# A change to a kernel

A Trainium2 kernel in Tile. Each change is traced through the code before it is run; then its result is given, and at the end why.

## The inputs

From the reference program:

~~~python
D_MODEL = 1024
BATCH = 1
SEQ = 256
DEPTH = 1
MEM_LEN = 256
CHUNK = 64
ML_HEADS = 4
ML_DV = D_MODEL // ML_HEADS
ML_DQK = ML_DV // 2
ML_QK_W = ML_HEADS * ML_DQK
ML_V_W = ML_HEADS * ML_DV
GDN_DK = 128
GDN_DV = 128
GDN_QK_HEADS = D_MODEL // GDN_DK
GDN_V_HEADS = 2 * GDN_QK_HEADS
GDN_QK_W = GDN_QK_HEADS * GDN_DK
GDN_V_W = GDN_V_HEADS * GDN_DV
GDN_CONV_CH = 2 * GDN_QK_W + GDN_V_W
CONV_K = 4
XA_HEADS = 4
XA_DH = D_MODEL // XA_HEADS
N_EXPERTS = 32
TOP_K = 4
D_EXPERT = D_MODEL
SWIGLU_LIMIT = 7.0
SWIGLU_ALPHA = 1.702
MOE_BLOCK = 256
DN_ALPHA = (2 * DEPTH) ** 0.25
DN_BETA = (8 * DEPTH) ** -0.25
LN_EPS = 1e-5
RMS_EPS = 1e-6
IN_SPLITS = (ML_QK_W, ML_QK_W, ML_V_W, ML_V_W, 2 * ML_HEADS,
             GDN_CONV_CH, GDN_V_W, GDN_V_HEADS, GDN_V_HEADS, D_MODEL, D_MODEL)
IN_W = sum(IN_SPLITS)
kernel_name = 'hybrid_mlstm_gdn_xattn_moe_deepnorm'
~~~

The reference program's inputs, by name, type and shape:

~~~text
x: float32 [1, 256, 1024]
mem: float32 [1, 256, 1024]
ln_in_g: float32 [1024]
ln_in_b: float32 [1024]
w_in: float32 [1, 1024, 11304]
ml_gate_bias: float32 [1, 8]
ml_norm_g: float32 [1, 1024]
gdn_conv_w: float32 [1, 4, 4096]
gdn_a_log: float32 [1, 16]
gdn_dt_bias: float32 [1, 16]
gdn_norm_g: float32 [1, 128]
w_branch_ml: float32 [1, 1024, 1024]
w_branch_gdn: float32 [1, 2048, 1024]
w_mix_out: float32 [1, 1024, 1024]
ln1_g: float32 [1, 1024]
ln1_b: float32 [1, 1024]
xa_wq: float32 [1, 1024, 1024]
xa_wk: float32 [1, 1024, 1024]
xa_wv: float32 [1, 1024, 1024]
xa_wo: float32 [1, 1024, 1024]
ln2_g: float32 [1, 1024]
ln2_b: float32 [1, 1024]
w_router: float32 [1, 1024, 32]
b_router: float32 [1, 32]
w_gu: float32 [1, 32, 1024, 2048]
b_gu: float32 [1, 32, 2048]
w_dn: float32 [1, 32, 1024, 1024]
b_dn: float32 [1, 32, 1024]
ln3_g: float32 [1, 1024]
ln3_b: float32 [1, 1024]
~~~

## The kernel

This version passes the check below. Parts that the changes do not touch are left out, as marked.

~~~python
from contextlib import ExitStack
import concourse.bass as bass
import concourse.tile as tile
from concourse import mybir
from concourse._compat import with_exitstack
F32 = mybir.dt.float32
F32R = mybir.dt.float32r
BF16 = mybir.dt.bfloat16
I32 = mybir.dt.int32
U32 = mybir.dt.uint32
AF = mybir.ActivationFunctionType
OP = mybir.AluOpType
AX = mybir.AxisListType
PSUM = bass.MemoryType.PSUM
DRAM = bass.MemoryType.DRAM
S = 256
D = 1024
KT = 8
CH = 64
NCH = S // CH
HQ = 8
HV = 16
MH = 4
NE = 32
# ... lines 25 to 31 stand in the diff
MQ0, MK0, MV0, MO0, MIF0 = 0, 512, 1024, 2048, 3072
CV0, GZ0, GA0, GM0, GG0 = 3080, 7176, 9224, 9256, 10280
class Block:
    def __init__(self, w2d, r0, c0, x, tm=False, first=True, last=True, evac=None, before=None, after=None):
        self.w2d, self.r0, self.c0, self.x, self.tm = w2d, r0, c0, x, tm
        self.first, self.last, self.evac, self.before, self.after = first, last, evac, before, after
        self.ps = None
@with_exitstack
def tile_layer(ctx: ExitStack, tc: tile.TileContext, A, out, stop=None):
    nc = tc.nc
    x2 = A["x"][0]
    mem2 = A["mem"][0]
    w_in = A["w_in"][0]
    ctx.enter_context(tc.manual_schedule())
    const = ctx.enter_context(tc.tile_pool(name="const", bufs=1))
    keep = ctx.enter_context(tc.tile_pool(name="keep", bufs=1))
    dram = ctx.enter_context(tc.tile_pool(name="dram", bufs=1, space=DRAM))
    pctx = ctx.enter_context(ExitStack())
    psum = pctx.enter_context(tc.tile_pool(name="psum", bufs=1, space=PSUM))
# ... lines 51 to 58 stand in the diff
    def ps_proj(name):
        return psum.tile([128, 512], F32, name=name, tag="pp", bufs=3)
    def ps_misc(name):
        return psum.tile([128, 512], F32, name=name, tag="pt", bufs=5)
    def a1(shape, dt, name):
        return act1.tile(shape, dt, name=name, tag="a1")
    def a2(shape, dt, name):
        return act2.tile(shape, dt, name=name, tag="a2")
    def t2(shape, name, dt=F32):
        return tmp.tile(shape, dt, name=name, tag="t2")
    def bcast_row(dst, ap1d):
        nc.gpsimd.dma_start(dst, bass.AP(tensor=ap1d.tensor, offset=ap1d.offset, ap=[[0, 128], [1, D]]))
    def dump(t):
        nc.sync.dma_start(out[0].rearrange("(t p) d -> p t d", p=128), t)
    blocks = []
    sides = []
    def load(b):
        b.raw = wpool.tile([128, KT, 256], F32, name="w_raw", tag="w_raw", bufs=2)
        for kh in range(2):
            r0 = b.r0 + kh * 512
            nc.sync.dma_start(b.raw[:, 4 * kh:4 * kh + 4],
                              b.w2d[r0:r0 + 512, b.c0:b.c0 + 256].rearrange("(k p) c -> p k c", p=128))
        b.hi, b.lo = [], []
    def split_part(b, c):
        if b.tm:
# ... lines 84 to 91 stand in the diff
        b.lo.append(lo)
    def half(b, c):
        xh, xl = b.x
        if b.ps is None:
            if b.last:
                b.ps = ps_proj("ps_proj").rearrange("p (c t) -> p c t", c=2)
            else:
                b.ps = [ps_proj("ps_proj0")[:, :256], ps_proj("ps_proj1")[:, :256]]
        cs = slice(c * 128, (c + 1) * 128)
        o = b.ps[c] if isinstance(b.ps, list) else b.ps[:, c]
        for k in range(KT):
            st, sp = b.first and k == 0, b.last and k == KT - 1
            if b.tm:
                wh, wl = b.hi[k // 4][:, k % 4], b.lo[k // 4][:, k % 4]
                nc.tensor.matmul(o, xh[:, k, cs], wh, start=st, stop=False, skip_group_check=True)
                nc.tensor.matmul(o, xh[:, k, cs], wl, start=False, stop=False, skip_group_check=True)
                nc.tensor.matmul(o, xl[:, k, cs], wh, start=False, stop=sp, skip_group_check=True)
            else:
                wh, wl = b.hi[c][:, k], b.lo[c][:, k]
                nc.tensor.matmul(o, wh, xh[:, k], start=st, stop=False, skip_group_check=True)
                nc.tensor.matmul(o, wh, xl[:, k], start=False, stop=False, skip_group_check=True)
                nc.tensor.matmul(o, wl, xh[:, k], start=False, stop=sp, skip_group_check=True)
# ... lines 114 to 119 left out
    def drain(g):
        if g in sides:
            for _ in g:
# ... lines 123 to 131 left out
    def run_blocks(seq, ahead=()):
# ... lines 133 to 136 left out
        for i, b in enumerate(seq):
            for c in range(2):
                if c == 0:
# ... lines 140 to 143 left out
                    while len(b.hi) < 2:
                        split_part(b, len(b.hi))
                nb = get(i + 1)
                if nb is not None and len(nb.hi) == c:
                    split_part(nb, c)
                if c == 0 and b.before:
                    b.before()
# ... lines 151 to 160 left out
    def evac_now(gen):
        for _ in gen:
            pass
    ident = const.tile([128, 128], F32, name="ident")
    imj = const.tile([128, 128], F32, name="imj")
    nc.gpsimd.iota(imj, pattern=[[1, 128]], base=0, channel_multiplier=-1, allow_small_or_imprecise_dtypes=True)
    nc.vector.tensor_scalar(ident, imj, 0.0, None, op0=OP.is_equal)
    ones = const.tile([128, 128], F32, name="ones")
    nc.vector.memset(ones, 1.0)
# ... lines 170 to 173 left out
    mt = a1([128, 2, D], F32, "mem_t")
    for t in range(2):
        nc.sync.dma_start(mt[:, t], mem2[t * 128:(t + 1) * 128])
    hres = keep.tile([128, 2, D], F32, name="hres")
    gb_in = a2([128, 2, D], F32, "ln_in_gb")
    bcast_row(gb_in[:, 0], A["ln_in_g"])
    bcast_row(gb_in[:, 1], A["ln_in_b"])
    def ln_norm(gb, mv, split_t=False):
        sd = sm.tile([128, 2], F32, name="ln_sd")
        nc.scalar.activation(sd, mv[:, :, 1], AF.Sqrt, bias=eps_ln)
        rs = sm.tile([128, 2], F32, name="ln_rs")
        nc.vector.reciprocal(rs, sd)
        for t in range(2):
            nc.vector.scalar_tensor_tensor(hres[:, t], hres[:, t], mv[:, t, 0:1], gb[:, 0], op0=OP.subtract, op1=OP.mult)
            nc.vector.scalar_tensor_tensor(hres[:, t], hres[:, t], rs[:, t:t + 1], gb[:, 1], op0=OP.mult, op1=OP.add)
            yield
    def transpose_split(src, hi, lo):
        for kp in range(KT // 2):
            ps = ps_misc("ps_tr").rearrange("p (k t) -> p k t", k=2)
            for k in range(2):
                for t in range(2):
                    nc.tensor.transpose(ps[:, k, t * 128:(t + 1) * 128],
                                        src[:, t, (2 * kp + k) * 128:(2 * kp + k + 1) * 128], ident)
            nc.scalar.copy(hi[:, 2 * kp:2 * kp + 2], ps)
            nc.vector.tensor_sub(lo[:, 2 * kp:2 * kp + 2], ps, hi[:, 2 * kp:2 * kp + 2])
            yield
    def small_params():
# ... lines 201 to 207 left out
        def col(dst, ap, off, n, step):
            nc.gpsimd.dma_start(dst, bass.AP(tensor=ap.tensor, offset=ap.offset + off, ap=[[step, n], [1, 1]]))
        col(rb[0:4, 0:1], A["ml_gate_bias"], 0, 4, 1)
        col(rb[64:68, 0:1], A["ml_gate_bias"], 4, 4, 1)
        for par in range(2):
            col(rb[96 + 8 * par:104 + 8 * par, 0:1], A["gdn_dt_bias"], par, 8, 2)
            col(rb[96 + 8 * par:104 + 8 * par, 1:2], A["gdn_a_log"], par, 8, 2)
        P["cw_r"] = t2([128, 128], "cw_r")
        nc.gpsimd.dma_start(P["cw_r"], A["gdn_conv_w"][0].rearrange("j (t c) -> (j t) c", c=128))
        P["ng_r"] = t2([9, 128], "ng_r")
        nc.gpsimd.dma_start(P["ng_r"][0:8], A["ml_norm_g"][0].rearrange("(t c) -> t c", c=128))
        nc.gpsimd.dma_start(P["ng_r"][8:9], A["gdn_norm_g"])
# ... lines 220 to 226 left out
    nc.vector.tensor_scalar(mask128, imj, 0.0, NEG, op0=OP.is_lt, op1=OP.mult)
    mask_t = mk_pool.tile([128, CH], F32, name="mask_t")
    mask_n = mk_pool.tile([128, CH], F32, name="mask_n")
    for par in range(2):
        q = slice(par * 64, par * 64 + 64)
        nc.vector.tensor_scalar(mask_t[q], imj[q, par * 64:par * 64 + 64], 0.0, NEG, op0=OP.is_lt, op1=OP.mult)
        nc.vector.tensor_scalar(mask_n[q], imj[q, par * 64:par * 64 + 64], 0.0, NEG, op0=OP.is_ge, op1=OP.mult)
    sel_m = mk_pool.tile([MH, MH, 128], F32, name="sel_m")
    nc.vector.tensor_copy(sel_m, ident[:MH, :MH][:, :, None].to_broadcast([MH, MH, 128]))
    sel_p = a2([16, HQ, 2, 64], F32, "sel_p")
    r16 = mk_pool.tile([16, 2, HQ], F32, name="r16")
    nc.vector.tensor_copy(r16, ident[:16, :16].rearrange("r (p h) -> r p h", p=2))
# ... lines 239 to 258 left out
    C = {}
    def gen_ln_in():
        st = sm.tile([128, 2, 2, 6], F32, name="ln_st0")
        mv = sm.tile([128, 2, 2], F32, name="ln_mv0")
        for t in range(2):
            for i in range(2):
                nc.vector.bn_stats(st[:, t, i], hres[:, t, i * 512:(i + 1) * 512])
# ... lines 266 to 268 left out
        yield from transpose_split(hres, hT_hi, hT_lo)
    def ev_xk(u):
        def f(ps):
            nc.scalar.copy(kT_sp[:, 2 * u:2 * u + 2], ps)
# ... lines 273 to 277 left out
    def gen_rows():
        fac = mk_pool.tile([128, 1], F32, name="fac")
        nc.scalar.activation(fac, P["rb"][:, 1:2], AF.Exp)
        nc.vector.tensor_scalar(fac, fac, -1.0, None, op0=OP.mult)
        rb = P["rb"]
        nc.scalar.copy(wsm_hi, wsm)
        nc.vector.tensor_sub(wsm_lo, wsm, wsm_hi)
        pv = ps_misc("ps_vec")
        nc.tensor.transpose(pv[:, 0:128], P["cw_r"], ident)
        nc.tensor.transpose(pv[:, 128:137], P["ng_r"], ident[:9, :9])
# ... lines 288 to 292 left out
        ps = ps_misc("ps_small")
# ... lines 294 to 365 left out
    def gen_decay():
# ... lines 367 to 371 left out
        for hp in range(4):
# ... lines 373 to 377 left out
            gc = gcol[:, :, 0, hs].rearrange("p c h -> p h c")
# ... lines 379 to 404 left out
    def ev_k(u, is_q):
        def f(ps):
# ... lines 407 to 430 left out
            for hh in range(2):
# ... lines 432 to 434 left out
                for c in range(NCH):
                    nc.scalar.activation(kdt[g][:, h0 + hh, c], pk[:, c], AF.Copy,
                                         scale=C["edec"][:, c, 2 * u + hh:2 * u + hh + 1])
# ... lines 438 to 460 left out
    def gen_inv():
# ... lines 462 to 469 left out
        am, xm, t1, xmt = inv1[:, 0], inv1[:, 1], inv2[:, 0], inv2[:, 1]
# ... lines 471 to 474 left out
        for _ in range(4):
# ... lines 476 to 499 left out
        for _ in range(IY):
            yield
        for hf in range(2):
# ... lines 503 to 512 left out
            for par in range(2):
                p0 = par * 64
                py = ps_misc("ps_y").rearrange("p (m i) -> p m i", i=32)
# ... lines 516 to 539 left out
    def gen_scan():
# ... lines 541 to 544 left out
        for c in range(NCH):
            V = {}
            def key_state(g):
# ... lines 548 to 553 left out
                t1 = t2([128, 4, 128], "sc_t")
# ... lines 555 to 632 left out
    M = {}
    def ev_mqk(u):
        def f(ps):
            if "qk" not in M:
                M["qk"] = a1([128, 2, MH, S], F32, "mqk")
            nc.scalar.activation(M["qk"][:, u // 2, 2 * (u % 2):2 * (u % 2) + 2], ps, AF.Copy,
                                 scale=1.0 if u < 2 else 128.0 ** -0.5)
# ... lines 640 to 650 left out
    def gen_mlstm():
# ... lines 652 to 655 left out
        def scores(hd):
            pa = ps_misc("ps_crow")
            nc.tensor.matmul(pa[:, :S], sel_m[:, hd], mc, start=True, stop=True)
            pb = ps_misc("ps_ms")
# ... lines 660 to 669 left out
        def values(hd):
# ... lines 671 to 683 left out
            for t in range(2):
                nc.scalar.activation(hm[:, t, hd * 256:(hd + 1) * 256], pn[:, t], AF.Copy, scale=v4[:, 0, hd, t:t + 1])
            jk = t2([128, 256], "ml_j")
            for t in range(2):
                nc.scalar.activation(jk, hm[:, t, hd * 256:(hd + 1) * 256], AF.Square, accum_out=v4[:, 1, hd, t:t + 1])
# ... lines 689 to 696 left out
        nc.scalar.activation(v4[:, 2], v4[:, 1], AF.Sqrt, bias=eps_rms, scale=1.0 / 256.0)
        nc.vector.reciprocal(v4[:, 2], v4[:, 2])
        for hd in range(MH):
            for t in range(2):
                hh = hm[:, t, hd * 256:(hd + 1) * 256]
                nc.vector.tensor_scalar(hh, hh, v4[:, 2, hd, t:t + 1], None, op0=OP.mult)
# ... lines 703 to 710 left out
    def ev_mo(u):
        def f(ps):
            drain(M["gen"])
            if "hT" not in M:
                M["hT"] = (a1([128, KT, S], F32R, "hmT_hi"), a1([128, KT, S], F32R, "hmT_lo"))
            hi, lo = M["hT"]
# ... lines 717 to 721 left out
            for k in range(2):
                for t in range(2):
                    nc.tensor.transpose(p[:, k, t * 128:(t + 1) * 128],
                                        hm[:, t, (2 * u + k) * 128:(2 * u + k + 1) * 128], ident)
            for k in range(2):
                nc.vector.scalar_tensor_tensor(sg[:, k], p[:, k], ng[:, 2 * u + k:2 * u + k + 1], sg[:, k],
                                               op0=OP.mult, op1=OP.mult)
            ks = slice(2 * u, 2 * u + 2)
            nc.scalar.copy(hi[:, ks], sg)
            nc.vector.tensor_sub(lo[:, ks], sg, hi[:, ks])
# ... lines 732 to 739 left out
    og = []
    def ev_gz(u):
        def f(ps):
            drain(C["scan"])
            if len(og) <= u // 4:
                og.append((a2([128, KT, S], F32R, f"og_hi{u // 4}"), a2([128, KT, S], F32R, f"og_lo{u // 4}")))
            sg = t2([128, 2, S], "gate_s")
            nc.scalar.activation(sg, ps, AF.Silu)
            hi, lo = og[u // 4]
            ks = slice(2 * (u % 4), 2 * (u % 4) + 2)
            nc.vector.tensor_mul(sg, sg, C["oT"][u // 4][:, ks])
            yield
            nc.scalar.copy(hi[:, ks], sg)
            nc.vector.tensor_sub(lo[:, ks], sg, hi[:, ks])
# ... lines 754 to 763 left out
    def ev_yg(u):
        def f(ps):
# ... lines 766 to 768 left out
            ks = slice(2 * u, 2 * u + 2)
# ... lines 770 to 772 left out
            nc.scalar.copy(mT[0][:, ks], sg)
# ... lines 774 to 778 left out
    def ev_res(which, u):
        def f(ps):
# ... lines 781 to 783 left out
            cs = slice(u * 256, (u + 1) * 256)
            nc.vector.scalar_tensor_tensor(hres[:, :, cs], hres[:, :, cs], ALPHA, ps, op0=OP.mult, op1=OP.add)
            for t in range(2):
                nc.vector.bn_stats(st[:, t, u], hres[:, t, cs])
# ... lines 788 to 794 left out
    wbm, wbg = A["w_branch_ml"][0], A["w_branch_gdn"][0]
    seq = [Block(A["xa_wk"][0], 0, u * 256, (memT_hi, memT_lo), evac=ev_xk(u)) for u in range(4)]
    conv = []
    for u, is_q in ((0, 1), (1, 1), (0, 0), (2, 1), (1, 0), (3, 1), (2, 0), (3, 0)):
        conv.append(Block(w_in, 0, CV0 + (0 if is_q else 1024) + u * 256, xh, evac=ev_k(u, bool(is_q))))
# ... lines 800 to 815 left out
    mix = [Block(A["w_mix_out"][0], 0, u * 256, None, tm=True, evac=ev_res(1, u)) for u in range(4)]
    load(seq[0])
    for t in range(2):
        nc.sync.dma_start(hres[:, t], x2[t * 128:(t + 1) * 128])
    for _ in transpose_split(mt, memT_hi, memT_lo):
# ... lines 821 to 827 left out
    conv[0].before = None
    def start_kk():
        def g():
            yield from gen_kk()
            yield from gen_inv()
            while C.get("v_done", 0) < HQ:
# ... lines 834 to 836 left out
    conv[10].before = start_kk
    def start_decay():
        spawn(gen_decay())
    conv[5].before = start_decay
# ... lines 841 to 849 left out
    for b in yml:
        b.x = M["hT"]
# ... lines 852 to 855 left out
    for u in range(4):
        br[3 * u + 1].x = og[0]
        br[3 * u + 2].x = og[1]
# ... lines 859 to 863 left out
    XA = {}
    def gen_mem2():
        mt2 = a1([128, 2, D], F32, "mem_t2")
        nc.gpsimd.dma_start(mt2, mem2.rearrange("(t p) d -> p t d", p=128))
        XA["m_hi"] = a1([128, KT, S], F32R, "memT2_hi")
        XA["m_lo"] = a1([128, KT, S], F32R, "memT2_lo")
        gb1 = XA["gb1"] = a1([128, 2, D], F32, "ln1_gb")
        bcast_row(gb1[:, 0], A["ln1_g"])
        bcast_row(gb1[:, 1], A["ln1_b"])
        for _ in range(3):
            yield
        yield from transpose_split(mt2, XA["m_hi"], XA["m_lo"])
    g_mem = spawn(gen_mem2())
    xv_b = [Block(A["xa_wv"][0], 0, u * 256, None, tm=True) for u in range(4)]
    xq_b = [Block(A["xa_wq"][0], 0, u * 256, None) for u in range(4)]
    wo_b = [Block(A["xa_wo"][0], 0, u * 256, None, tm=True, evac=ev_res(2, u)) for u in range(4)]
    run_blocks(mix, xv_b[:2])
    drain(g_mem)
    for g in list(sides):
        drain(g)
    for b in xv_b:
# ... lines 885 to 892 stand in the diff
    def load_expert_tile():
        n = W["n"]
        if n >= NE * 12:
# ... lines 896 to 905 stand in the diff
            k = i - 8
            nc.sync.dma_start(w.rearrange("p (k c) -> p k c", k=2),
                              A["w_dn"][0, e, k * 256:(k + 1) * 256, :].rearrange("(k p) c -> p k c", p=128))
        W["t"][e, i] = w
    wr = late.tile([128, KT, NE], F32, name="wr")
    nc.gpsimd.dma_start(wr, A["w_router"][0].rearrange("(k p) e -> p k e", p=128))
    br = late.tile([128, 1], F32, name="br")
    nc.gpsimd.memset(br, 0.0)
    nc.gpsimd.dma_start(br[0:NE], A["b_router"].rearrange("o e -> e o"))
    bgu = late.tile([128, 512], F32, name="bgu")
    for g in range(4):
        nc.gpsimd.dma_start(bgu[g * 32:(g + 1) * 32], A["b_gu"][0, :, g * 512:(g + 1) * 512])
    bdn = late.tile([64, 512], F32, name="bdn")
    for g in range(2):
        nc.gpsimd.dma_start(bdn[g * 32:(g + 1) * 32], A["b_dn"][0, :, g * 512:(g + 1) * 512])
    io32 = late.tile([128, NE], F32, name="io32")
    nc.gpsimd.iota(io32, pattern=[[1, NE]], base=0, channel_multiplier=0, allow_small_or_imprecise_dtypes=True)
    io64 = late.tile([128, CAP], F32, name="io64")
    nc.gpsimd.iota(io64, pattern=[[1, CAP]], base=0, channel_multiplier=0, allow_small_or_imprecise_dtypes=True)
    tri = late.tile([128, 128], BF16, name="tri")
    nc.vector.tensor_scalar(tri, imj, 0.0, None, op0=OP.is_gt)
    ones_b = late.tile([128, 128], BF16, name="ones_b")
    nc.vector.memset(ones_b, 1.0)
    g2r = late.tile([16, 128], F32, name="g2r")
    nc.gpsimd.dma_start(g2r[0:8], A["ln2_g"].rearrange("o (k p) -> (o k) p", p=128))
    nc.gpsimd.dma_start(g2r[8:16], A["ln2_b"].rearrange("o (k p) -> (o k) p", p=128))
    def gen_ln1():
        yield from ln_norm(XA["gb1"], LN[1][1])
        XA["h_hi"] = a1([128, KT, S], F32R, "h1T_hi")
        XA["h_lo"] = a1([128, KT, S], F32R, "h1T_lo")
# ... lines 936 to 944 stand in the diff
                XA["v"] = a1([128, 2, D], F32, "xv")
            nc.scalar.copy(XA["v"][:, :, u * 256:(u + 1) * 256], ps)
            return
            yield
        return f
    def attention(hd, q):
        kT = XA["kT"]
        if "o" not in XA:
            XA["o"] = (ax([128, KT, S], F32R, "xoT_hi"), ax([128, KT, S], F32R, "xoT_lo"))
        pss = ps_misc("ps_xs").rearrange("p (t m) -> p t m", t=2)
        pb = t2([128, 2, S], "x_p")
# ... lines 956 to 961 left out
        for t in range(2):
            nc.scalar.activation(pb[:, t], pss[:, t], AF.Exp, bias=v4[:, t, 0:1], accum_out=v4[:, t, 1:2])
        nc.vector.reciprocal(v4[:, :, 2], v4[:, :, 1])
        for t in range(2):
            nc.vector.tensor_scalar(pb[:, t], pb[:, t], v4[:, t, 2:3], None, op0=OP.mult)
        yield
        ppt = ps_misc("ps_xpt").rearrange("p (m t) -> p m t", m=2)
        for m in range(2):
            for t in range(2):
                nc.tensor.transpose(ppt[:, m, t * 128:(t + 1) * 128], pb[:, t, m * 128:(m + 1) * 128], ident)
        pT = t2([128, 2, S], "x_pT")
        nc.scalar.copy(pT, ppt)
        yield
        po = ps_misc("ps_xo").rearrange("p (d t) -> p d t", d=2)
        for d in range(2):
            for m in range(2):
                c0 = hd * 256 + d * 128
                nc.tensor.matmul(po[:, d], XA["v"][:, m, c0:c0 + 128], pT[:, m], start=m == 0, stop=m == 1)
        ks = slice(2 * hd, 2 * hd + 2)
        nc.scalar.copy(XA["o"][0][:, ks], po)
        nc.vector.tensor_sub(XA["o"][1][:, ks], po, XA["o"][0][:, ks])
    def ev_xq(u):
        def f(ps):
            q = t2([128, 2, S], "x_q")
            nc.scalar.activation(q, ps, AF.Copy, scale=1.0 / 16.0)
            yield
            yield from attention(u, q)
        return f
    for u in range(4):
        xv_b[u].evac = ev_xv(u)
        xq_b[u].evac = ev_xq(u)
# ... lines 993 to 1000 stand in the diff
    for g in list(sides):
        drain(g)
    for b in xq_b:
        b.x = (XA["h_hi"], XA["h_lo"])
    run_blocks(xq_b, xv_b[3:] + wo_b[:1])
    run_blocks(xv_b[3:], wo_b[:2])
    for g in list(sides):
        drain(g)
    for b in wo_b:
        b.x = XA["o"]
    while W["n"] < RING1:
        load_expert_tile()
# ... lines 1013 to 1053 stand in the diff
        nc.tensor.matmul(pl[g * 32:(g + 1) * 32, :S], wr[:, k], h2T[:, k], start=k < 4, stop=k >= 4)
    lgT = sm.tile([128, S], F32, name="lgT", bufs=1)
    nc.vector.tensor_scalar(lgT, pl[:, :S], br, None, op0=OP.add)
# ... lines 1057 to 1071 stand in the diff
        return psum.tile([128, 512], F32, name=name, tag="px", bufs=2)
    def ps_gu(name):
        return psum.tile([128, 512], F32, name=name, tag="pgu", bufs=2)
    pacc = [[psum.tile([128, 512], F32, name=f"pacc{t}{n}") for n in range(2)] for t in range(2)]
    lg = moe.tile([128, 2, NE], F32, name="lg")
    nc.vector.tensor_reduce(lg, pl2.rearrange("p t g e -> p t e g"), axis=AX.X, op=OP.add)
    top = moe.tile([128, 2, 8], F32, name="top")
    tix = moe.tile([128, 2, 8], U32, name="tix")
    for t in range(2):
        nc.vector.max(top[:, t], lg[:, t])
        nc.vector.max_index(tix[:, t], top[:, t], lg[:, t])
    tif = moe.tile([128, 2, 8], F32, name="tif")
    nc.vector.tensor_copy(tif, tix)
    oh4 = moe.tile([128, 2, 4, NE], F32, name="oh4")
    for t in range(2):
        nc.vector.tensor_tensor(oh4[:, t], io32[:, None, :].to_broadcast([128, 4, NE]),
                                tif[:, t, 0:4][:, :, None].to_broadcast([128, 4, NE]), op=OP.is_equal)
    rtd = moe.tile([128, 2, NE], F32, name="rtd")
    nc.vector.tensor_reduce(rtd, oh4.rearrange("p t k e -> p t e k"), axis=AX.X, op=OP.add)
    rtb = moe.tile([128, 2, NE], BF16, name="rtb")
    nc.vector.tensor_copy(rtb, rtd)
    pp = ps_x("ps_pos")[:, :3 * NE].rearrange("p (t e) -> p t e", t=3)
    nc.tensor.matmul(pp[:, 0], tri, rtb[:, 0], start=True, stop=True)
    nc.tensor.matmul(pp[:, 1], ones_b, rtb[:, 0], start=True, stop=False)
    nc.tensor.matmul(pp[:, 1], tri, rtb[:, 1], start=False, stop=True)
    nc.tensor.matmul(pp[:, 2], ones_b, rtb[:, 0], start=True, stop=False)
    nc.tensor.matmul(pp[:, 2], ones_b, rtb[:, 1], start=False, stop=True)
# ... lines 1099 to 1106 stand in the diff
        oh = mt2.tile([128, 2, EB, CAP], F32, name="oh", tag="oh", bufs=2)
        for t in range(2):
            nc.vector.tensor_tensor(oh[:, t], io64[:, None, :].to_broadcast([128, EB, CAP]),
                                    pos[:, t, b * EB:(b + 1) * EB][:, :, None].to_broadcast([128, EB, CAP]),
                                    op=OP.is_equal)
        xg = mt2.tile([128, KT, EB, CAP], F32, name="xg", tag="xg", bufs=2)
        for kp in range(2):
            ps = ps_x("ps_xg").rearrange("p (k e) -> p k e", k=4)
# ... lines 1115 to 1126 stand in the diff
    nc.scalar.activation(w4, w4, AF.Exp)
    nc.vector.tensor_reduce(wsum[:, :, 0], w4, axis=AX.X, op=OP.add)
    nc.vector.reciprocal(wsum[:, :, 1], wsum[:, :, 0])
    nc.vector.tensor_mul(w4, w4, wsum[:, :, 1:2].to_broadcast([128, 2, 4]))
    for t in range(2):
        nc.vector.tensor_mul(oh4[:, t], oh4[:, t], w4[:, t][:, :, None].to_broadcast([128, 4, NE]))
    gate = moe.tile([128, 2, NE], F32, name="gate")
    nc.vector.tensor_reduce(gate, oh4.rearrange("p t k e -> p t e k"), axis=AX.X, op=OP.add)
    ov = moe.tile([128, NE], F32, name="ov")
    nc.vector.tensor_scalar(ov, cnt, float(CAP), None, op0=OP.is_gt)
    zr32 = moe.tile([128, NE], F32, name="zr32")
    nc.vector.memset(zr32, 0.0)
    rank = moe.tile([128, NE], F32, name="rank")
    nc.vector.tensor_tensor_scan(rank, zr32, ov, 0.0, op0=OP.add, op1=OP.add)
    nov = moe.tile([1, 1], I32, name="nov")
# ... lines 1142 to 1152 stand in the diff
        nc.vector.tensor_copy(g2, gate[:, :, None, :].to_broadcast([128, 2, 2, NE]))
        for t in range(2):
            nc.tensor.transpose(pgt[:64, t * 128:(t + 1) * 128], g2[:, t].rearrange("p a e -> p (a e)"), ident)
# ... lines 1156 to 1166 stand in the diff
        sg = m2([128, 512], "sw_s")
        nc.scalar.activation(sg, g, AF.Sigmoid, scale=1.702)
        u = m2([128, 512], "sw_u")
        nc.vector.tensor_scalar(u, pu, 7.0, -7.0, op0=OP.min, op1=OP.max)
        nc.vector.scalar_tensor_tensor(g, u, 1.0, g, op0=OP.add, op1=OP.mult)
        nc.vector.tensor_mul(g, g, sg)
        return g
    def combine(e, ct, y):
# ... lines 1175 to 1189 stand in the diff
        pg = ps_gu("ps_g")
        pu = ps_gu("ps_u")
        for i, w in enumerate((pg, pu)):
            for n in range(2):
                g = 2 * i + n
                nc.tensor.matmul(w[n * 64:n * 64 + 64],
                                 ident[g * 32:(g + 1) * 32, g * 32 + e:g * 32 + e + 1].to_broadcast([NE, CAP]),
                                 bgu[g * 32:(g + 1) * 32], start=True, stop=False,
                                 tile_position=(g * 32, n * 64))
        for k in range(KT):
            for w, c0 in ((pg, 0), (pu, D)):
                for n in range(2):
                    nc.tensor.matmul(w[n * 64:n * 64 + 64], xg[:, k, ei], wt[e, k][:, c0 + n * 512:c0 + (n + 1) * 512],
                                     start=False, stop=k == KT - 1)
# ... lines 1204 to 1209 stand in the diff
        for b in range(4):
            nc.tensor.transpose(pa[:, b * 128:(b + 1) * 128], a[:, b * 128:(b + 1) * 128], ident)
        aT = m2([128, 4, 2, CAP], "aT")
        nc.scalar.copy(aT.rearrange("p b n s -> p (b n s)"), pa)
# ... lines 1214 to 1220 stand in the diff
            wd = wt[e, 8 + k // 2].rearrange("p (k c) -> p k c", k=2)[:, k % 2]
            for n in range(2):
                nc.tensor.matmul(py[n * 64:n * 64 + 64], aT[:, k % 4, k // 4], wd[:, n * 512:(n + 1) * 512],
                                 start=k == 0, stop=k == KT - 1)
        y = m2([128, 512], "y")
# ... lines 1226 to 1293 stand in the diff
    for t in range(2):
        for i in range(2):
            nc.vector.bn_stats(st3[:, t, i], acc[:, t, i * 512:(i + 1) * 512])
        nc.vector.bn_aggr(mv3[:, t], st3[:, t])
    nc.scalar.activation(sd3, mv3[:, :, 1], AF.Sqrt, bias=eps_ln)
    nc.vector.reciprocal(sd3, sd3)
    for t in range(2):
        nc.vector.scalar_tensor_tensor(acc[:, t], acc[:, t], mv3[:, t, 0:1], gb3[:, 0], op0=OP.subtract, op1=OP.mult)
        nc.vector.scalar_tensor_tensor(acc[:, t], acc[:, t], sd3[:, t:t + 1], gb3[:, 1], op0=OP.mult, op1=OP.add)
        nc.sync.dma_start(out[0, t * 128:(t + 1) * 128], acc[:, t])
_INS = ['x', 'mem', 'ln_in_g', 'ln_in_b', 'w_in', 'ml_gate_bias', 'ml_norm_g', 'gdn_conv_w', 'gdn_a_log',
        'gdn_dt_bias', 'gdn_norm_g', 'w_branch_ml', 'w_branch_gdn', 'w_mix_out', 'ln1_g', 'ln1_b',
        'xa_wq', 'xa_wk', 'xa_wv', 'xa_wo', 'ln2_g', 'ln2_b', 'w_router', 'b_router', 'w_gu', 'b_gu',
        'w_dn', 'b_dn', 'ln3_g', 'ln3_b']
def kernel(**inputs):
# ... lines 1309 to 1315 left out
    for name in _INS:
        a = _np.ascontiguousarray(inputs[name])
        arrays[f"in_{name}_dram"] = a
        aps[name] = nc.dram_tensor(f"in_{name}_dram", a.shape, _mybir.dt.from_np(a.dtype), kind="ExternalInput").ap()
    out = nc.dram_tensor("out_0_dram", (1, S, D), _mybir.dt.from_np(_np.dtype("float32")), kind="ExternalOutput").ap()
# ... lines 1321 to 1324 left out
~~~

## The check

Each version is built for the chip and then run in the instruction-level simulator with its race detector on. The run must end, and the outputs must be finite and agree with the reference within bounds. A version can fail by a data race, a semaphore race, a deadlock, NaN or inf, wrong values, a read of memory that it has not written, or a refusal by the build. The simulator fills memory that was never written with NaN and refuses most reads of bytes that still belong to an earlier tile. Tile gives a tile its slot at its first write; tiles of one tag take their slots in the order in which the code first writes them, while other ready work may be reordered; a deadlock over slots is found when the kernel is built.

## Change 1, to the kernel above

~~~diff
--- before.py
+++ after.py
@@ -25,7 +25,8 @@
 CAP = 64
 ALPHA = 2.0 ** 0.25
 NEG = -1.0e30
-RING1, RING2 = 6, 8
+RING1, RING2, RING3 = 6, 8, 6
+RING = RING1 + RING2 + RING3
 GM_AT = []
 IY = 6
 GM_PRE = 3
@@ -51,8 +52,9 @@
     sm = ctx.enter_context(tc.tile_pool(name="small", bufs=2))
     rctx = ctx.enter_context(ExitStack())
     wpool = rctx.enter_context(tc.tile_pool(name="wpool", bufs=1, side="right"))
-    act1 = rctx.enter_context(tc.tile_pool(name="act1", bufs=6, side="right"))
-    tmp = rctx.enter_context(tc.tile_pool(name="tmp", bufs=9, side="right"))
+    actx = ctx.enter_context(ExitStack())
+    act1 = actx.enter_context(tc.tile_pool(name="act1", bufs=6, side="right"))
+    tmp = actx.enter_context(tc.tile_pool(name="tmp", bufs=9, side="right"))
     lctx = ctx.enter_context(ExitStack())
     act2 = lctx.enter_context(tc.tile_pool(name="act2", bufs=9))
     mk_pool = lctx.enter_context(tc.tile_pool(name="mix_small", bufs=1))
@@ -84,8 +86,8 @@
             shape, raw = [128, 4, 256], b.raw[:, 4 * c:4 * c + 4]
         else:
             shape, raw = [128, KT, 128], b.raw[:, :, c * 128:(c + 1) * 128]
-        hi = wpool.tile(shape, F32R, name="w_hi", tag="w_hi", bufs=4)
-        lo = wpool.tile(shape, F32R, name="w_lo", tag="w_lo", bufs=4)
+        sp = wpool.tile([128, 2] + shape[1:], F32R, name="w_sp", tag="w_sp", bufs=4)
+        hi, lo = sp[:, 0], sp[:, 1]
         nc.scalar.copy(hi, raw)
         nc.vector.tensor_sub(lo, raw, hi)
         b.hi.append(hi)
@@ -885,8 +887,9 @@
         b.x = (XA["m_hi"], XA["m_lo"])
     lctx.close()
     late = ctx.enter_context(tc.tile_pool(name="late", bufs=1, reuse_waits="tile"))
-    xa2 = ctx.enter_context(tc.tile_pool(name="xa2", bufs=3, reuse_waits="tile"))
     ring1 = ctx.enter_context(tc.tile_pool(name="ring1", bufs=RING1, reuse_waits="tile"))
+    xctx = ctx.enter_context(ExitStack())
+    xa2 = xctx.enter_context(tc.tile_pool(name="xa2", bufs=3, reuse_waits="tile"))
     def ax(shape, dt, name):
         return xa2.tile(shape, dt, name=name, tag="ax")
     W = {"n": 0, "pool2": None, "t": {}}
@@ -896,10 +899,15 @@
             return
         W["n"] += 1
         e, i = divmod(n, 12)
-        if n % (RING1 + RING2) < RING1:
+        r = n % RING
+        if r < RING1:
             w = ring1.tile([128, 2 * D], F32, name="ew1", tag="ew1")
+        elif r < RING1 + RING2:
+            w = W["pool2"].tile([128, 2 * D], F32, name="ew2", tag="ew2")
+        elif r < RING1 + RING2 + 2:
+            w = wpool.tile([128, 2 * D], F32, name="ew3", tag="w_raw", bufs=2)
         else:
-            w = W["pool2"].tile([128, 2 * D], F32, name="ew2", tag="ew2")
+            w = wpool.tile([128, 2 * D], F32, name="ew4", tag="w_sp", bufs=4)
         if i < 8:
             nc.sync.dma_start(w, A["w_gu"][0, e, i * 128:(i + 1) * 128, :])
         else:
@@ -936,9 +944,6 @@
         yield from transpose_split(hres, XA["h_hi"], XA["h_lo"])
         kT = XA["kT"] = a1([128, KT, S], F32, "kT")
         nc.gpsimd.dma_start(kT.rearrange("p k t -> p (k t)"), kT_d)
-        gb2 = XA["gb2"] = ax([128, 2, D], F32, "ln2_gb")
-        bcast_row(gb2[:, 0], A["ln2_g"])
-        bcast_row(gb2[:, 1], A["ln2_b"])
     def ev_xv(u):
         def f(ps):
             if "v" not in XA:
@@ -993,8 +998,12 @@
     def fetch():
         if W["n"] < RING1:
             load_expert_tile()
-    for b in xv_b + xq_b + wo_b:
+    def fetch2():
+        while W["n"] < RING1 + RING2:
+            load_expert_tile()
+    for b in xv_b + xq_b:
         b.before = fetch
+    wo_b[1].before = fetch2
     g_ln1 = spawn(gen_ln1())
     run_blocks(xv_b[:3], xq_b[:2])
     drain(g_ln1)
@@ -1013,41 +1022,37 @@
     if stop == "h1":
         dump(hres)
         return
+    actx.close()
+    W["pool2"] = ring2 = ctx.enter_context(tc.tile_pool(name="ring2", bufs=RING2, side="right", reuse_waits="tile"))
     run_blocks(wo_b)
+    while W["n"] < RING:
+        load_expert_tile()
     pg2 = ps_misc("ps_g2")
     nc.tensor.transpose(pg2[:, :16], g2r, ident[:16, :16])
     g2c = late.tile([128, 16], F32, name="g2c")
     nc.vector.tensor_copy(g2c, pg2[:, :16])
-    h2 = hres
+    z = hres
     sd2 = sm.tile([128, 2], F32, name="ln2_sd")
     mv2 = LN[2][1]
     nc.scalar.activation(sd2, mv2[:, :, 1], AF.Sqrt, bias=eps_ln)
     nc.vector.reciprocal(sd2, sd2)
     for t in range(2):
-        nc.vector.tensor_scalar(h2[:, t], h2[:, t], mv2[:, t, 0:1], sd2[:, t:t + 1], op0=OP.subtract, op1=OP.mult)
-    gb2 = XA["gb2"]
-    def affine_rows():
-        for t in range(2):
-            nc.vector.tensor_mul(h2[:, t], h2[:, t], gb2[:, 0])
-            nc.vector.tensor_add(h2[:, t], h2[:, t], gb2[:, 1])
-    if stop == "h2":
-        affine_rows()
-        dump(h2)
-        return
+        nc.vector.tensor_scalar(z[:, t], z[:, t], mv2[:, t, 0:1], sd2[:, t:t + 1], op0=OP.subtract, op1=OP.mult)
+    def affine_col(dst, src, k, on_act):
+        g, b = g2c[:, k:k + 1], g2c[:, 8 + k:9 + k]
+        if on_act:
+            nc.scalar.activation(dst, src, AF.Identity, bias=b, scale=g)
+        else:
+            nc.vector.tensor_scalar(dst, src, g, b, op0=OP.mult, op1=OP.add)
     h2T = ax([128, KT, S], F32, "h2T")
     for kp in range(KT // 2):
         ps = ps_misc("ps_h2T").rearrange("p (k t) -> p k t", k=2)
         for t in range(2):
             for k in range(2):
                 nc.tensor.transpose(ps[:, k, t * 128:(t + 1) * 128],
-                                    h2[:, t, (2 * kp + k) * 128:(2 * kp + k + 1) * 128], ident)
+                                    z[:, t, (2 * kp + k) * 128:(2 * kp + k + 1) * 128], ident)
         for k in range(2):
-            kk = 2 * kp + k
-            if k:
-                nc.scalar.activation(h2T[:, kk], ps[:, k], AF.Identity, bias=g2c[:, 8 + kk:9 + kk], scale=g2c[:, kk:kk + 1])
-            else:
-                nc.vector.tensor_scalar(h2T[:, kk], ps[:, k], g2c[:, kk:kk + 1], g2c[:, 8 + kk:9 + kk],
-                                        op0=OP.mult, op1=OP.add)
+            affine_col(h2T[:, 2 * kp + k], ps[:, k], 2 * kp + k, bool(k))
     pl = ps_misc("ps_lg")
     for k in range(KT):
         g = k % 4
@@ -1057,15 +1062,11 @@
     pl2 = ps_misc("ps_lgT")[:, :S].rearrange("p (t g e) -> p t g e", t=2, g=4)
     for t in range(2):
         nc.tensor.transpose(pl2[:, t].rearrange("p g e -> p (g e)"), lgT[:, t * 128:(t + 1) * 128], ident)
-    rctx.close()
+    xctx.close()
     pctx.close()
-    moe = ctx.enter_context(tc.tile_pool(name="moe", bufs=1, side="right", reuse_waits="tile"))
-    mt2 = ctx.enter_context(tc.tile_pool(name="moe_tmp", bufs=8, side="right", reuse_waits="tile"))
-    ring2 = ctx.enter_context(tc.tile_pool(name="ring2", bufs=RING2, side="right", reuse_waits="tile"))
+    moe = ctx.enter_context(tc.tile_pool(name="moe", bufs=1, reuse_waits="tile"))
+    mt2 = ctx.enter_context(tc.tile_pool(name="moe_tmp", bufs=6, reuse_waits="tile"))
     psum = ctx.enter_context(tc.tile_pool(name="psum2", bufs=1, space=PSUM, reuse_waits="tile"))
-    W["pool2"] = ring2
-    while W["n"] < RING1 + RING2:
-        load_expert_tile()
     def m2(shape, name, dt=F32):
         return mt2.tile(shape, dt, name=name, tag="t2")
     def ps_x(name):
@@ -1099,8 +1100,6 @@
     pos = moe.tile([128, 2, NE], F32, name="pos")
     nc.vector.scalar_tensor_tensor(pos, pp[:, 0:2], 1.0, rtd, op0=OP.add, op1=OP.mult)
     nc.vector.tensor_scalar(pos, pos, -1.0, None, op0=OP.add)
-    cnt = moe.tile([128, NE], F32, name="cnt")
-    nc.vector.tensor_copy(cnt, pp[:, 2])
     EB = 2
     XG = {}
     def gather(b):
@@ -1115,12 +1114,14 @@
             for k in range(4):
                 kk = 4 * kp + k
                 for t in range(2):
-                    nc.tensor.matmul(ps[:, k], h2[:, t, kk * 128:(kk + 1) * 128],
+                    nc.tensor.matmul(ps[:, k], z[:, t, kk * 128:(kk + 1) * 128],
                                      oh[:, t].rearrange("p e s -> p (e s)"), start=t == 0, stop=t == 1)
-            (nc.scalar.copy if kp else nc.vector.tensor_copy)(xg[:, 4 * kp:4 * kp + 4].rearrange("p k e s -> p k (e s)"), ps)
+            for k in range(4):
+                affine_col(xg[:, 4 * kp + k].rearrange("p e s -> p (e s)"), ps[:, k], 4 * kp + k, bool(k % 2))
         XG[b] = (oh, xg)
-    affine_rows()
     gather(0)
+    cnt = moe.tile([128, NE], F32, name="cnt")
+    nc.vector.tensor_copy(cnt, pp[:, 2])
     w4 = moe.tile([128, 2, 4], F32, name="w4")
     wsum = moe.tile([128, 2, 2], F32, name="wsum")
     nc.vector.tensor_tensor(w4, top[:, :, 0:4], top[:, :, 0:1].to_broadcast([128, 2, 4]), op=OP.subtract)
@@ -1142,11 +1143,7 @@
     nc.vector.tensor_copy(nov, rank[0:1, NE - 1:NE])
     gov = moe.tile([128, 2, NE], F32, name="gov")
     nc.vector.scalar_tensor_tensor(gov, pos, float(CAP), gate, op0=OP.is_ge, op1=OP.mult)
-    acc = ax([128, 2, D], F32, "acc")
-    gb3 = ax([128, 2, D], F32, "ln3_gb")
-    bcast_row(gb3[:, 0], A["ln3_g"])
-    bcast_row(gb3[:, 1], A["ln3_b"])
-    def init_acc():
+    def expert_biases():
         pgt = ps_x("ps_gT")
         gT = m2([64, S], "gT")
         g2 = m2([128, 2, 2, NE], "g2")
@@ -1156,11 +1153,9 @@
         nc.vector.tensor_copy(gT, pgt[:64, :S])
         for t in range(2):
             for n in range(2):
-                ns = slice(n * 512, (n + 1) * 512)
                 q = slice(n * 32, n * 32 + 32)
-                pb = ps_x("ps_bdn")
-                nc.tensor.matmul(pb, gT[q, t * 128:(t + 1) * 128], bdn[q], start=True, stop=True)
-                nc.vector.scalar_tensor_tensor(acc[:, t, ns], h2[:, t, ns], ALPHA, pb, op0=OP.mult, op1=OP.add)
+                nc.tensor.matmul(pacc[t][n], gT[q, t * 128:(t + 1) * 128], bdn[q], start=True, stop=False,
+                                 skip_group_check=True)
     def swiglu(pg, pu):
         g = m2([128, 512], "sw_g")
         nc.vector.tensor_scalar(g, pg, 7.0, None, op0=OP.min)
@@ -1175,15 +1170,71 @@
         for t in range(2):
             for n in range(2):
                 q = slice(n * 64, n * 64 + 64)
-                nc.tensor.matmul(pacc[t][n], ct[q, t * 128:(t + 1) * 128], y[q], start=e == 0, stop=e == NE - 1,
+                nc.tensor.matmul(pacc[t][n], ct[q, t * 128:(t + 1) * 128], y[q], start=False, stop=e == NE - 1,
                                  skip_group_check=True)
+    def overflow(acc, ovt, brow, ovw):
+        hT, aT = ovt[:, 0], ovt[:, 1]
+        cur = moe.tile([128, 1], F32, name="cur")
+        nc.vector.memset(cur, 1.0)
+        sel = moe.tile([128, NE], F32, name="ov_sel")
+        gc = moe.tile([128, 4], F32, name="ov_gc")
+        scr = moe.tile([128, NE], F32, name="ov_scr")
+        eid = moe.tile([1, 1], I32, name="ov_eid")
+        n_ov = nc.values_load(nov[0:1, 0:1], min_val=0, max_val=NE)
+        with tc.For_i(0, n_ov, 1):
+            nc.vector.scalar_tensor_tensor(sel, rank, cur, ov, op0=OP.is_equal, op1=OP.mult)
+            nc.vector.tensor_scalar(cur, cur, 1.0, None, op0=OP.add)
+            for t in range(2):
+                nc.vector.scalar_tensor_tensor(scr, gov[:, t], 1.0, sel, op0=OP.mult, op1=OP.mult,
+                                               accum_out=gc[:, t:t + 1])
+            nc.vector.scalar_tensor_tensor(scr, io32, 1.0, sel, op0=OP.mult, op1=OP.mult, accum_out=gc[:, 2:3])
+            nc.vector.tensor_copy(eid, gc[0:1, 2:3])
+            ev = nc.sync.value_load(eid[0:1, 0:1], min_val=0, max_val=NE - 1)
+            nc.sync.dma_start(brow, A["b_gu"][0, bass.ds(ev, 1)])
+            nw = 0
+            for t in range(2):
+                for k in range(0, KT, 4):
+                    ps = ps_x("ov_hT")
+                    for i in range(4):
+                        nc.tensor.transpose(ps[:, i * 128:(i + 1) * 128], z[:, t, (k + i) * 128:(k + i + 1) * 128], ident)
+                    for i in range(4):
+                        affine_col(hT[:, k + i], ps[:, i * 128:(i + 1) * 128], k + i, bool(i % 2))
+                for j in range(2):
+                    pgu = [ps_gu("ov_g"), ps_gu("ov_u")]
+                    for i in range(2):
+                        c0 = i * D + j * 512
+                        nc.tensor.matmul(pgu[i], ones[0:1, :], brow[:, c0:c0 + 512], start=True, stop=False)
+                    for k in range(KT):
+                        w = ovw[nw % 2].rearrange("p (i c) -> p i c", i=2)[:, :, :512]
+                        nw += 1
+                        src = A["w_gu"][0, bass.ds(ev, 1), k * 128:(k + 1) * 128, :]
+                        src = src.rearrange("o p (i c) -> p (o i) c", i=2)[:, :, j * 512:(j + 1) * 512]
+                        nc.sync.dma_start(w, src)
+                        for i in range(2):
+                            nc.tensor.matmul(pgu[i], hT[:, k], w[:, i], start=False, stop=k == KT - 1)
+                    a = swiglu(pgu[0], pgu[1])
+                    pa = ps_x("ov_pa")
+                    for b in range(4):
+                        nc.tensor.transpose(pa[:, b * 128:(b + 1) * 128], a[:, b * 128:(b + 1) * 128], ident)
+                    nc.scalar.copy(aT[:, 4 * j:4 * j + 4].rearrange("p b s -> p (b s)"), pa)
+                py = [ps_gu("ov_y0"), ps_gu("ov_y1")]
+                for k in range(KT):
+                    w = ovw[nw % 2][:, :D]
+                    nw += 1
+                    nc.sync.dma_start(w, A["w_dn"][0, bass.ds(ev, 1), k * 128:(k + 1) * 128, :].rearrange("o p c -> (o p) c"))
+                    for n in range(2):
+                        nc.tensor.matmul(py[n], aT[:, k], w[:, n * 512:(n + 1) * 512], start=k == 0, stop=k == KT - 1)
+                for n in range(2):
+                    ns = slice(n * 512, (n + 1) * 512)
+                    nc.vector.scalar_tensor_tensor(acc[:, t, ns], py[n], gc[:, t:t + 1], acc[:, t, ns],
+                                                   op0=OP.mult, op1=OP.add)
     pend = None
     def expert(e):
         nonlocal pend
         oh, xg = XG[e // EB]
         ei = e % EB
         wt = W["t"]
-        og = m2([128, 2, 2, CAP], "ohg")
+        og = mt2.tile([128, 2, 2, CAP], F32, name="ohg", tag="t1", bufs=3)
         for t in range(2):
             nc.vector.tensor_scalar(og[:, t], oh[:, t, ei:ei + 1].to_broadcast([128, 2, CAP]),
                                     gate[:, t, e:e + 1], None, op0=OP.mult)
@@ -1204,6 +1255,8 @@
         a = swiglu(pg, pu)
         if pend:
             combine(*pend)
+        elif e == 0:
+            expert_biases()
         if ei == EB - 1 and e + 1 < NE:
             gather(e // EB + 1)
         pa = ps_x("ps_aT")
@@ -1214,7 +1267,7 @@
         pc = ps_x("ps_ct")
         for t in range(2):
             nc.tensor.transpose(pc[:, t * 128:(t + 1) * 128], og[:, t].rearrange("p a s -> p (a s)"), ident)
-        ct = m2([128, S], "ct")
+        ct = mt2.tile([128, S], F32, name="ct", tag="t1", bufs=3)
         nc.vector.tensor_copy(ct, pc[:, :S])
         py = ps_x("ps_y")
         for k in range(KT):
@@ -1226,68 +1279,31 @@
         nc.scalar.copy(y, py)
         pend = (e, ct, y)
     for e in range(NE):
-        while W["n"] < min(NE * 12, 12 * (e + 1) + RING1 + RING2):
+        while W["n"] < min(NE * 12, 12 * (e + 1) + RING):
             load_expert_tile()
+        if e == NE - 1:
+            acc = ring1.tile([128, 2, D], F32, name="acc", tag="ew1")
+            gb2 = ring1.tile([128, 2, D], F32, name="ln2_gb", tag="ew1")
+            bcast_row(gb2[:, 0], A["ln2_g"])
+            bcast_row(gb2[:, 1], A["ln2_b"])
+            gb3 = ring2.tile([128, 2, D], F32, name="ln3_gb", tag="ew2")
+            bcast_row(gb3[:, 0], A["ln3_g"])
+            bcast_row(gb3[:, 1], A["ln3_b"])
+            for t in range(2):
+                nc.vector.scalar_tensor_tensor(acc[:, t], z[:, t], ALPHA, gb2[:, 0], op0=OP.mult, op1=OP.mult)
+                nc.vector.scalar_tensor_tensor(acc[:, t], gb2[:, 1], ALPHA, acc[:, t], op0=OP.mult, op1=OP.add)
+            ovt = ring2.tile([128, 2, KT, 128], F32, name="ov_t", tag="ew2")
+            brow = ring2.tile([128, 2 * D], F32, name="ov_b", tag="ew2")[0:1]
+            ovw = [ring2.tile([128, 2 * D], F32, name="ov_w", tag="ew2") for _ in range(2)]
+            combine(*pend)
+            pend = None
+            overflow(acc, ovt, brow, ovw)
         expert(e)
-        if e == 0:
-            init_acc()
     combine(*pend)
     for t in range(2):
         for n in range(2):
             ns = slice(n * 512, (n + 1) * 512)
             nc.vector.tensor_add(acc[:, t, ns], acc[:, t, ns], pacc[t][n])
-    cur = moe.tile([128, 1], F32, name="cur")
-    nc.vector.memset(cur, 1.0)
-    n_ov = nc.values_load(nov[0:1, 0:1], min_val=0, max_val=NE)
-    with tc.For_i(0, n_ov, 1):
-        sel = moe.tile([128, NE], F32, name="ov_sel")
-        nc.vector.scalar_tensor_tensor(sel, rank, cur, ov, op0=OP.is_equal, op1=OP.mult)
-        nc.vector.tensor_scalar(cur, cur, 1.0, None, op0=OP.add)
-        gc = moe.tile([128, 4], F32, name="ov_gc")
-        scr = moe.tile([128, NE], F32, name="ov_scr")
-        for t in range(2):
-            nc.vector.scalar_tensor_tensor(scr, gov[:, t], 1.0, sel, op0=OP.mult, op1=OP.mult, accum_out=gc[:, t:t + 1])
-        nc.vector.scalar_tensor_tensor(scr, io32, 1.0, sel, op0=OP.mult, op1=OP.mult, accum_out=gc[:, 2:3])
-        eid = moe.tile([1, 1], I32, name="ov_eid")
-        nc.vector.tensor_copy(eid, gc[0:1, 2:3])
-        ev = nc.sync.value_load(eid[0:1, 0:1], min_val=0, max_val=NE - 1)
-        brow = ring1.tile([128, 2 * D], F32, name="ov_b", tag="ew1")[0:1]
-        nc.sync.dma_start(brow, A["b_gu"][0, bass.ds(ev, 1)])
-        aT = ring1.tile([128, 2, KT, 128], F32, name="ov_aT", tag="ew1")
-        aT = [aT[:, t] for t in range(2)]
-        for j in range(2):
-            pgu = [[ps_gu("ov_g"), ps_gu("ov_u")], [pacc[0][0], pacc[0][1]]]
-            for t in range(2):
-                for i in range(2):
-                    c0 = i * D + j * 512
-                    nc.tensor.matmul(pgu[t][i], ones[0:1, :], brow[:, c0:c0 + 512], start=True, stop=False)
-            for k in range(KT):
-                w = ring2.tile([128, 2, D], F32, name="ov_w", tag="ew2")[:, :, :512]
-                src = A["w_gu"][0, bass.ds(ev, 1), k * 128:(k + 1) * 128, :]
-                src = src.rearrange("o p (i c) -> p (o i) c", i=2)[:, :, j * 512:(j + 1) * 512]
-                nc.sync.dma_start(w, src)
-                for t in range(2):
-                    for i in range(2):
-                        nc.tensor.matmul(pgu[t][i], h2T[:, k, t * 128:(t + 1) * 128], w[:, i],
-                                         start=False, stop=k == KT - 1)
-            for t in range(2):
-                a = swiglu(pgu[t][0], pgu[t][1])
-                pa = ps_x("ov_pa")
-                for b in range(4):
-                    nc.tensor.transpose(pa[:, b * 128:(b + 1) * 128], a[:, b * 128:(b + 1) * 128], ident)
-                nc.scalar.copy(aT[t][:, 4 * j:4 * j + 4].rearrange("p b s -> p (b s)"), pa)
-        py = [[pacc[1][0], pacc[1][1]], [ps_gu("ov_y0"), ps_gu("ov_y1")]]
-        for k in range(KT):
-            w = ring2.tile([128, 2 * D], F32, name="ov_wd", tag="ew2")[:, :D]
-            nc.sync.dma_start(w, A["w_dn"][0, bass.ds(ev, 1), k * 128:(k + 1) * 128, :].rearrange("o p c -> (o p) c"))
-            for t in range(2):
-                for n in range(2):
-                    nc.tensor.matmul(py[t][n], aT[t][:, k], w[:, n * 512:(n + 1) * 512], start=k == 0, stop=k == KT - 1)
-        for t in range(2):
-            for n in range(2):
-                ns = slice(n * 512, (n + 1) * 512)
-                nc.vector.scalar_tensor_tensor(acc[:, t, ns], py[t][n], gc[:, t:t + 1], acc[:, t, ns],
-                                               op0=OP.mult, op1=OP.add)
     st3 = moe.tile([128, 2, 2, 6], F32, name="ln_st3")
     mv3 = moe.tile([128, 2, 2], F32, name="ln_mv3")
     sd3 = moe.tile([128, 2], F32, name="ln_sd3")
~~~

### Trace

1. Diff, in order.
   - Constants: a third ring share, `RING` = 6+8+6 = 20.
   - Pools: `act1` and `tmp` move to `actx`. `wpool` stays in `rctx`, which is no longer closed early.
   - `split_part`: one `w_sp` tile with 4 buffers holds hi and lo.
   - `ring1` now opens before `xa2`, which sits in `xctx`.
   - `load_expert_tile`: tags `ew1`, `ew2`, `w_raw`, `w_sp`.
   - `gb2` leaves `gen_ln1`, and `fetch2` is added.
   - `actx.close()` and `ring2` come before `run_blocks(wo_b)`.
   - `z` stays without its affine part. `affine_col` serves `h2T`, `xg` and the overflow path.
   - `moe` and `moe_tmp` move left, with 6 buffers. `cnt` moves behind `gather(0)`.
   - `expert_biases` seeds `pacc`. `combine` uses `start=False`.
   - `og` and `ct` use tag `t1`.
   - At e = 31 `acc`, `gb2`, `gb3` and the overflow buffers come from the rings. The overflow loop runs before expert 31.

2. Shapes of shared tags. For both forms of block, `[128, 2] + shape[1:]` is 2·1024 words, 8192 bytes. `w_raw` is 8·256 words, 8192 bytes. An expert tile is 2·1024 words, 8192 bytes. `ov_t` is 2·8·128 words, also 8192. `sp[:, 0]` keeps the shape that `half` indexes. All fit.

3. Ring arithmetic. Before expert 0 the loads reach n = 31, and loads 20..31 reuse the places of 0..11. They stand on the sync queue until expert 0's matmuls read those tiles. Expert 0 needs nothing later from that queue, so it runs. A middle trip, e = 15, loads up to n = 211, whose place is that of n = 191, expert 15's last. At e = 30 the bound is min(384, 392) = 384, and n = 383 reuses 363, a tile of expert 30. At e = 31 nothing remains to load.

4. Are there slots for the new tiles at e = 31? Expert 31 owns 372..383. 372 and 373 have remainders 12 and 13 (`ew2`), 374 and 375 are in `w_raw`, 376..379 in `w_sp`, 380..383 in `ew1`. So `ew1` has 6−4 = 2 slots from expert 30, exactly `acc` and `gb2`. `ew2` has 8−2 = 6, and `gb3`, `ov_t`, `ov_b` and two `ov_w` take 5. None waits for expert 31, so a loop placed ahead of it does not wait on work behind it.

5. Does moving `cnt` close a cycle? `px` has two slots. `pp` holds one until `nc.vector.tensor_copy(cnt, pp[:, 2])`. `gather(0)` takes two `ps_xg` tiles. With strict rotation the second would need `pp`'s slot: PE waits for `cnt`, which stands behind VectorE copies that wait for PE. That would be a deadlock.

6. The slot rule decides step 5. In the passing version `xa2` has three slots: `ln2_gb`, `xoT_hi`, `xoT_lo`, then `h2T` is written before `affine_rows()` reads `gb2` for the last time. Rotation would hand `h2T` the slot of `gb2`, and that order would deadlock. Since that version passes, a tile takes any released slot. Here the first `ps_xg` is released by its four `affine_col` calls, all written before the second's matmuls, so the second takes that slot while `pp` keeps its own. The cycle does not form.

7. Temporary slots. Expert e writes five `t2` tiles: g, s, u, aT, y. Only y(e) outlives it, until the next `combine`; six slots suffice. Expert 0 adds `g2` and `gT`: with `a` live beside them there are three live, and the dead ones free slots before aT and y. For `t1`, ct(e) lives beside og(e+1), and ct(e) is read by `combine` before ct(e+1) is written. Three slots suffice.

8. PSUM. `px` 2 + `pgu` 2 + four `pacc` = 8 banks. `expert_biases` writes each whole `pacc` bank with `start=True`, clearing stale bits, and 32 `combine` calls add, the last with `stop`. Overflow now uses only `px` and `pgu`, so the open sums survive. Different row tiles write `pacc[t][1]` (rows 32–63, then 64–127), and the Trainium skill's PSUM page forbids that at the same time. `combine(0)` waits for `y`, copied from `py`, whose matmuls follow the bias ones; the Trainium skill's TensorE page says matmuls complete in program order. The two writes are apart.

9. Values. `xg` = z gathered, times g, plus b. An empty slot now holds b instead of 0; its output is multiplied by a zero row of `ct`, since `og` is `oh` times the gate, and stays finite. `acc` = (z·ALPHA)·g, then b·ALPHA + that, which is ALPHA·h2. The expert bias moved from `acc` to `pacc`, added once at the end. The overflow path transposes `z` and applies g2c, giving h2ᵀ for tokens of t, and weighs by `gc[:, t]`. Nothing reads `hres` expecting the affine part.

10. Overflow loop. `cur` is set to 1 outside and raised inside. `hT` is fully written (k = 0..7) before use, and `aT` parts 0..7 by j = 0, 1. `nw` goes 0..23 per t, and each buffer is rewritten on the same path as its readers. `brow` is loaded each trip before `ones[0:1, :]` multiplies it. `combine(*pend)` is done and `pend` is None, so expert 31 skips both branches. The weights of expert 31 are in flight at loop entry; Tile sets all semaphores, and nothing printed shows a missing wait.

11. Pool lifetimes. At `actx.close()` the sides are drained and `wo_b` reads `XA["o"]` in `xa2`. The first and last lines of `ev_res` are left out; the printed ones use no `tmp` tile. `fetch2` runs at the second `wo_b` block, after `pool2` is set. `xa2` holds o_hi, o_lo, `h2T`: three of three. `xctx.close()` follows the last `h2T` read, and `xa2` is the top of the left side. `ring2` sits above `wpool` on the right.

12. Space in the last phase. Rings and `wpool`: 49152 + 65536 + 49152 = 163840. `late`: 1024+32+2048+2048+128+256+256+256+512+64 = 6624 (br rounded to 32). `moe_tmp`: 12288+3072+2048+8192 = 25600. `moe`: about 3744. `hres`: 8192. Sum 208000. The limit is about 208 KiB, about 212,800, leaving about 4,800. Three const tiles take 1536 and `lgT` 1024, leaving about 2,200 for the eps columns and `small` tiles. Those printed are tens of bytes each, doubled. Some lines are left out, so the total cannot be closed fully; what is printed fits.

13. Operands. `affine_col` reads one PSUM tensor with [128, 1] SBUF scalars on VectorE or ScalarE and writes fp32 SBUF. `g2c` is copied before the first call. The new `acc` instructions read only SBUF. All are legal.

14. Weighing. No certain fault appears. The thinnest points are the space of step 12 and the loop entered with loads outstanding. The riskiest new access is the second `ps_xg` of `gather(0)` while `pp` is unread by `cnt`; it is closed by the `affine_col` loop that releases the first `ps_xg`. The forecast is a pass.

Verdict before the run: it passes the check (chance of passing: 80 in 100).

### Result

The version passed the check.

## Why change 1 passed

A near version deadlocked:

~~~text
DeadlockException: Deadlock detected!
Tile sw_g_10613 (needed by I-10539, BassTileLoopBlock from kernel.py::1184) is waiting for a slot of tag 't2' of pool 'moe_tmp' (bufs=6); only 1 of that tag's slots is held (by y_10502), but this control-flow block can't start until as many are free as its body uses.
If the tiles on a line above must be live at the same time, raise bufs= for their tag or give some of them another tag.
  line 1335, in kernel: with _tile.TileContext(nc) as tc:
~~~

From that version to this one:

~~~diff
--- before.py
+++ after.py
@@ -1256,5 +1256,5 @@
         if pend:
             combine(*pend)
-        else:
+        elif e == 0:
             expert_biases()
         if ei == EB - 1 and e + 1 < NE:
@@ -1296,4 +1296,6 @@
             brow = ring2.tile([128, 2 * D], F32, name="ov_b", tag="ew2")[0:1]
             ovw = [ring2.tile([128, 2 * D], F32, name="ov_w", tag="ew2") for _ in range(2)]
+            combine(*pend)
+            pend = None
             overflow(acc, ovt, brow, ovw)
         expert(e)
~~~

The riskiest place is the entry to the overflow loop, now placed before the last expert. The message states the rule: a control-flow block cannot start until as many slots of a tag are free "as its body uses". Each trip calls `swiglu` four times, and each call writes three `t2` tiles. That makes twelve tiles for a tag with six slots, so the block likely wants all six free.

After expert 30, `pend` still holds its `y`, tag `t2`, which only `combine` reads. In the near version that `combine` stood inside `expert(31)`, behind the loop. The message names this pair: `sw_g_10613`, needed by the loop block, waits while `y_10502` holds one slot. The loop waited for a release that came only after it.

Here `combine(*pend)` stands before `overflow(acc, ovt, brow, ovw)`, so the last reader of `y` precedes the block. `pend = None` stops expert 31 from combining it twice. With `pend` empty, the old `else:` would have called `expert_biases()` again, with `start=True` on the open `pacc` sums, and lost them (not run). `elif e == 0:` closes that.

On a chip. No chip run of this version is shown, and a pass in the simulator leaves that open.

The trace in hindsight. The forecast was right, but its slot reasoning missed the decisive risk. Step 7 says "six slots suffice" for experts only and never counts `t2` at loop entry. Step 4 tests loop entry for the ring tags alone. Step 10 notes that `combine(*pend)` is done, but uses it only for the branches in `expert`, not for the slot it frees.

One number is false: step 10, "`nw` goes 0..23 per t". `nw = 0` stands outside the loop over t, so the second t uses 24..47; the parity is unchanged.

Step 12 recounts to 208000, but rests partly on left-out tiles; the pass settles that space. Step 11 leaned on left-out lines of `ev_res`. Step 6 inferred the slot rule; the pass settles the doubt over `cnt`.

To carry over. When a dynamic loop is moved ahead of other work, list for each tag its body uses the tiles still live at entry. A tile whose last reader stands behind the loop can keep the block from ever starting.
